# A change to a kernel

A Trainium2 kernel in Tile. Each change is traced through the code before it is run; then its result is given, and at the end why.

## The inputs

From the reference program:

~~~python
D_MODEL = 1024
BATCH = 1
SEQ = 1024
DEPTH = 1
DEC_BATCH = 1
DEC_SEQ = 256
PAST_LEN = 128
GRID_W = 64
N_HEADS = 8
HEAD_DIM = 64
ATTN_WIDTH = N_HEADS * HEAD_DIM
CONV_WIDTH = D_MODEL - ATTN_WIDTH
WIN_H_MAX = 8
WIN_W = 16
Q_COL_BLOCK = 16
K_COL_BLOCK = Q_COL_BLOCK + WIN_W
D_FF = 2816
PROJ_WIDTH = 3 * ATTN_WIDTH + 3 * CONV_WIDTH + 2 * D_MODEL
DEEPNORM_ALPHA = (2 * DEPTH) ** 0.25
DEEPNORM_BETA = (8 * DEPTH) ** -0.25
LN_EPS = 1e-5
kernel_name = 'hybrid_natten_shortconv_deepnorm_encoder'
_first_inputs = setup_inputs
_narrow_inputs = setup_inputs
~~~

The reference program's inputs, by name, type and shape:

~~~text
x_prompt: float32 [1, 1024, 1024]
x_sample: float32 [1, 256, 1024]
w_in: float32 [1, 1024, 5120]
b_in: float32 [1, 5120]
attn_rpb: float32 [1, 8, 15, 31]
sc_conv_w: float32 [1, 3, 512]
sc_conv_b: float32 [1, 512]
w_br_attn: float32 [1, 512, 1024]
w_br_conv: float32 [1, 512, 1024]
w_o: float32 [1, 1024, 1024]
b_o: float32 [1, 1024]
ln1_g: float32 [1, 1024]
ln1_b: float32 [1, 1024]
ffn_w_up: float32 [1, 1024, 5632]
ffn_b_up: float32 [1, 5632]
ffn_conv_w: float32 [1, 3, 5632]
ffn_conv_b: float32 [1, 5632]
ffn_w_down: float32 [1, 2816, 1024]
ffn_b_down: float32 [1, 1024]
ln2_g: float32 [1, 1024]
ln2_b: float32 [1, 1024]
~~~

## The kernel

This version passes the check below. Parts that the changes do not touch are left out, as marked.

~~~python
import math
from contextlib import ExitStack
import concourse.bass as bass
import concourse.tile as tile
from concourse import mybir
from concourse._compat import with_exitstack
from concourse.masks import make_identity
F32 = mybir.dt.float32
F32R = mybir.dt.float32r
BF16 = mybir.dt.bfloat16
AF = mybir.ActivationFunctionType
ALU = mybir.AluOpType
PSUM = bass.MemoryType.PSUM
DRAM = bass.MemoryType.DRAM
P = 128
D = 1024
NK = D // P
SEQS = (1024, 256)
T = sum(SEQS)
TP = SEQS[0]
NT = T // P
FFT = 22
NP = 4
ALPHA = 2.0 ** 0.25
EPS = 1e-5
QSCALE = 64 ** -0.5
BIG = 3.0e38
LAG_T, LAG_V = 5, 7
CHUNKS = ((0, 512), (512, 512), (1024, 256))
PARTS = (slice(0, TP), slice(TP, T))
V_BIN, V_BUP, V_CW, V_CB, V_SW, V_SB, V_G1, V_B1 = 0, 40, 84, 216, 260, 272, 276, 284
NV = 292
@with_exitstack
def encoder_kernel(ctx: ExitStack, tc: tile.TileContext, a: dict, y_prompt, y_sample):
    nc = tc.nc
    def pool(name, side="left", bufs=1, space=None):
        kw = {} if space is None else {"space": space}
        if space is None:
            kw["side"] = side
        return tc.alloc_tile_pool(name=name, bufs=bufs, reuse_waits="tile", **kw)
    ET = mybir.EngineType
    HALF, HT = T // 2, NT // 2
    const = pool("const")
    dram = ctx.enter_context(tc.tile_pool(name="dram", bufs=1, space=DRAM))
    def passes(out, ops, first=True, last=True):
        n = len(ops)
        for i, (l, r) in enumerate(ops):
            nc.tensor.matmul(out, lhsT=l, rhs=r, start=(first and i == 0), stop=(last and i == n - 1))
    def block_view(t, cs):
        if cs.start < TP:
            return t[:, :TP].rearrange("p (r c q) -> p c r q", r=16, c=8)[:, cs.start // P:cs.stop // P]
        return t[:, TP:T].rearrange("p (r c q) -> p c r q", r=4, c=8)
    def blocked(ap, cs):
        return ap.rearrange("p (c r q) -> p c r q", q=8, r=16 if cs.start < TP else 4)
    def diff(dst, p, q):
        nc.vector.tensor_tensor(dst, p, q, ALU.subtract)
    def split2(hi, lo, src):
        nc.scalar.copy(hi, src)
        diff(lo, src, hi.bitcast(F32))
    def split3(x, k, src):
        split2(*(o[:, k, :].rearrange("p (t c) -> p t c", c=P) for o in x), src)
    ORDER = (1, 2, 6, 7, 4, 5, 3)
    class Sevens:
        def __init__(self, seq, st, xops, uw, src, raw_tile, sum_tile, c_tile):
            self.seq, self.st, self.xops, self.uw, self.src = seq, st, xops, uw, src
            self.raw_tile, self.sum_tile, self.c_tile = raw_tile, sum_tile, c_tile
            self.pos = {ip: n for n, ip in enumerate(seq)}
            self.pairs = 1 + max(i for i, _ in seq)
            self.raws, self.sums, self.wops, self.slots, self.c, self.later = {}, {}, {}, {}, ({}, {}), {}
            self.done = set()
        def at_slot(self, n, f):
            self.later.setdefault(n, []).append(f)
        def run_slot(self, n):
            todo = self.later.get(n, [])
            while todo:
                todo.pop(0)()
        def load(self, i, g):
            if i < self.pairs:
                self.raws[i, g] = self.raw_tile(i, g)
                nc.sync.dma_start(out=self.raws[i, g], in_=self.src(i, g))
        def blocks(self, i):
            return [self.raws[i, g][:, c * 512:(c + 1) * 512] for g in range(2) for c in range(2)]
        def sums_a(self, i):
            if i < self.pairs:
                a11, a12, a21, a22 = self.blocks(i)
                self.sums[i] = self.sum_tile(i)
                nc.gpsimd.tensor_tensor(self.sums[i], a21, a22, ALU.add)
                nc.gpsimd.tensor_tensor(a21, a11, a21, ALU.subtract)
        def weights(self, n):
# ... lines 90 to 93 left out
            a11, a12, a21, a22 = self.blocks(i)
            src = {1: a11, 2: a12, 6: a11, 7: a21, 4: a22, 5: self.sums.get(i), 3: a22}[p]
            wh, wl = self.wops[n] = [self.uw.tile([P, 512], F32R, tag=tag, name=tag, bufs=3) for tag in ("uh", "ul")]
            split2(wh, wl, src)
            if p == 1:
                if i not in self.sums:
                    self.sums_a(i)
                nc.gpsimd.tensor_tensor(a11, self.sums[i], a11, ALU.subtract)
            if p == 4:
                nc.gpsimd.tensor_tensor(a22, a12, a11, ALU.subtract)
# ... lines 104 to 106 left out
        def product(self, n):
            ps = self.st[n % 4 // 2].tile([P, 2, 512], F32, tag="st", name="ps_x7")
            (wh, wl), (xh, xl) = self.wops.pop(n), self.xops[self.seq[n][1]]
            for h in range(2):
                xs = slice(h * 320, (h + 1) * 320)
                passes(ps[:, h, :320], [(l[:, k * P:(k + 1) * P], r[:, k, xs])
                                        for k in range(4) for l, r in ((wh, xh), (wh, xl), (wl, xh))])
            self.slots[n] = ps[:, :, :320]
        def evict(self, n):
            i, p = self.seq[n]
            ps = self.slots.pop(n)
            if p in (1, 7):
                self.c[p == 7][i] = self.c_tile(i, int(p == 7))
            e1, o1, e2, o2 = (c[i][:, h * HALF:(h + 1) * HALF].rearrange("p (b c) -> p b c", b=2) if i in c else None
                              for c in self.c for h in range(2))
            if p == 1:
                nc.scalar.copy(o1, ps)
            for d, q in {1: (), 2: ((e1, o1),), 6: ((o1, o1),), 7: ((o2, o1),), 4: ((e2, o2),), 5: ((o2, o2), (o1, o1)),
                         3: ((o1, o1),)}[p]:
                nc.vector.tensor_tensor(d, ps, q, ALU.add)
# ... lines 127 to 135 left out
    warm = vp.tile([P, 512], BF16, name="warm")
    nc.vector.memset(warm, 0.0)
    wps = pa.tile([P, 512], F32, tag="pa", name="ps_w")
    for n in range(8):
        nc.tensor.matmul(wps, lhsT=warm[:, :P], rhs=warm, start=True, stop=True)
    def pair_of(p, pl):
        return [p.tile([P, 4, HALF], F32R, name=f"x{part}{pl}") for part in "hl"]
# ... lines 143 to 145 left out
    for tag in ("uh", "ul"):
        uw.tile([P, 512], F32R, tag=tag, name=tag, bufs=3)
    def up_tile(tag, dt=F32):
        return up.tile([P, T], dt, tag=tag, name=tag, bufs={"c0": 2, "c1": 1, "o": 3, "wr": 2}[tag])
# ... lines 150 to 152 left out
    def xblock(k, h):
        return xr[k][:, h * HALF:(h + 1) * HALF].rearrange("p (t c) -> p t c", c=P)
    def load_x(k):
        raw = vp.tile([P, 512], F32, tag="raw", name="wvraw", bufs=2)
        wv[k] = [vp.tile([P, 512], F32R, name=f"wv{part}{k}") for part in "hl"]
        cuts = {0: (0, 256, HALF, T), 4: (0, HALF, T)}.get(k, (0, T))
        for c0, c1 in zip(cuts, cuts[1:]):
            nc.sync.dma_start(out=xr[k][:, c0:c1], in_=a["xT"][k * P:(k + 1) * P, c0:c1])
            if c0 == 0:
                nc.sync.dma_start(out=raw, in_=a["w_v"][k * P:(k + 1) * P, :])
            for b0, b1 in ((c0, c1),) if c1 - c0 < T else ((0, HALF), (HALF, T)):
                h = b0 // HALF
                hi, lo = (o[:, k % 4, b0 - h * HALF:b1 - h * HALF] for o in xops[plain[k // 4, h]])
                split2(hi, lo, xr[k][:, b0:b1])
                if b0 == 0:
                    split2(*wv[k], raw)
    def differ(k):
        b11, b12, b21, b22 = (xblock(k + r, h) for r in (0, 4) for h in range(2))
        diff(b12, b12, b11)
        diff(b22, b22, b12)
        diff(b11, b22, b11)
        diff(b21, b21, b22)
        split3(xops[6], k, b22)
    def v_mm(ps, t, k):
        (xh, xl), c = xops[plain[k // 4, t // HT]], slice(t % HT * P, (t % HT + 1) * P)
        passes(ps, [(xh[:, k % 4, c], wv[k][0]), (xl[:, k % 4, c], wv[k][0]), (xh[:, k % 4, c], wv[k][1])],
               first=(k == 0), last=(k == NK - 1))
    NPAIR = 18
    TILES = ([(j, 4 + j) for j in range(NP)] + [(12, 20), (13, 21), (16, 17), (14, 22), (15, 23), (18, 19)] +
# ... lines 182 to 184 left out
    pr7 = Sevens(seq, st, xops, uw, lambda i, g: a["w_in"][TILES[i][g]],
                 lambda i, g: uw.tile([P, 1024], F32, tag=f"ur{g}", name="ur", bufs=2),
                 lambda i: uw.tile([P, 512], F32, tag="us", name="us"),
                 lambda i, g: up_tile(f"c{g}"))
    v_dram = dram.tile([NT, P, 512], F32, name="v_dram")
    ps = {t: pa.tile([P, 512], F32, tag="pa", name="ps_v") for t in range(8)}
    KPAIRS = (0, 4, 1, 5, 2, 6, 3, 7)
    for n, k in enumerate(KPAIRS):
        load_x(k)
        for t in range(8):
# ... lines 195 to 200 left out
    vec = const.tile([P, NV], F32, name="vec")
    nc.sync.dma_start(out=vec, in_=a["vecs"])
    ident = const.tile([P, P], F32, name="ident")
    make_identity(nc, ident)
    def v(i):
        return vec[:, i:i + 1]
    qb = const.tile([P, NP], F32, name="qb")
# ... lines 208 to 211 left out
    t44 = const.tile([P, 2 * FFT], F32, name="t44")
    nw2 = const.tile([P, 2 * FFT], F32, name="nw2")
# ... lines 214 to 223 left out
    def wd_tile():
        return wdp.tile([P, 2, 512], F32, tag="wd", name="wd", bufs=2)
    vts = {}
    def v_out(t):
        vts[t // 2] = vts.get(t // 2) or wd_tile()
        vt = vts[t // 2][:, t % 2]
        nc.scalar.copy(vt, ps[t])
        nc.sync.dma_start(out=v_dram[t], in_=vt)
    for t in range(8):
        v_out(t)
    pr7.weights(2)
    for t in range(8, NT):
        ps[t] = pa.tile([P, 512], F32, tag="pa", name="ps_v")
# ... lines 237 to 246 left out
    qk_dram = dram.tile([2 * NP, 3, 2, 64, T], F32, name="qk_dram")
    yc_dram = dram.tile([NP, P, T], F32, name="yc_dram")
    sg_dram = dram.tile([2, NK, P, T], F32, name="sg_dram")
    cvs = {}
    def shift_add(c, src, w0, w2, seqs=(0, 1)):
        for j in seqs:
            s, n = j * TP, SEQS[j]
            nc.vector.scalar_tensor_tensor(c[:, s + 1:s + n], src[:, s:s + n - 1], w0, c[:, s + 1:s + n], ALU.mult, ALU.add)
            nc.vector.scalar_tensor_tensor(c[:, s:s + n - 1], src[:, s + 1:s + n], w2, c[:, s:s + n - 1], ALU.mult, ALU.add)
    def bias(f):
        return v(V_BIN + f)
    def post_qk(j, e):
        def begin(g):
            c = pr7.c[g][j]
            if g == 0:
                nc.vector.tensor_scalar(c, c, -QSCALE, qb[:, j:j + 1], ALU.mult, ALU.add)
            else:
                nc.vector.tensor_scalar(c, c, bias(4 + j), None, ALU.add)
            hi = up_tile("o", F32R)
            nc.scalar.copy(hi, c)
            keep(hi, ((0, 0),) if g == 0 else ((1, 0), (1, 1)))
            pr7.at_slot(e + 2 - g, lambda: low(g, c, hi))
        def low(g, c, hi):
            lo = up_tile("o", F32R)
            diff(lo, c, hi.bitcast(F32))
            keep(lo, ((0, 1),) if g == 0 else ((2, 0), (2, 1)))
        def keep(x, places):
            for m, half in places:
                for hh in range(2):
                    nc.sync.dma_start(out=qk_dram[2 * j + hh, m, half], in_=x[hh * 64:hh * 64 + 64, :].bitcast(F32))
# ... lines 277 to 280 left out
        def product(part):
            u, gc = pr7.c[0][i], pr7.c[1][i]
            if part == 0:
                nc.scalar.activation(u, u, AF.Identity, bias=bias(12 + ct))
                nc.scalar.activation(gc, gc, AF.Identity, bias=bias(20 + ct))
                cu.append(up_tile("o"))
            cs = PARTS[part]
            nc.vector.tensor_tensor(block_view(cu[0], cs), blocked(gc[:, cs], cs), blocked(u[:, cs], cs), ALU.mult)
        def middle():
            cvs[ct] = up_tile("o")
            nc.scalar.activation(cvs[ct], cu[0], AF.Identity, bias=v(V_SB + ct), scale=v(V_SW + 4 + ct))
        def taps(j):
            shift_add(cvs[ct], cu[0], v(V_SW + ct), v(V_SW + 8 + ct), (j,))
        for n, f in ((0, lambda: product(0)), (1, lambda: product(1)), (1, middle), (2, lambda: taps(0)), (3, lambda: taps(1))):
            pr7.at_slot(e + n, f)
    def post_conv_out(i, ct, e):
        def begin(g):
            c = pr7.c[g][i]
            nc.scalar.activation(c, c, AF.Identity, bias=bias(16 + ct + g))
            for cs in PARTS:
                nc.vector.tensor_tensor(blocked(c[:, cs], cs), blocked(c[:, cs], cs), block_view(cvs[ct + g], cs), ALU.mult)
            nc.sync.dma_start(out=yc_dram[ct + g], in_=c)
        pr7.at_slot(e - 1, lambda: begin(1))
        pr7.at_slot(e + 1, lambda: begin(0))
    def post_gates(i, e):
        def gate(g):
            c, f = pr7.c[g][i], TILES[i][g]
            nc.scalar.activation(c, c, AF.Sigmoid, bias=bias(f))
            nc.sync.dma_start(out=sg_dram[(f - 24) // NK, (f - 24) % NK], in_=c)
        pr7.at_slot(e - 1, lambda: gate(1))
        pr7.at_slot(e, lambda: gate(0))
    NS = len(seq)
    for i, (f, _) in enumerate(TILES):
        e = pr7.pos[i, 3] + 1
        if f < NP:
# ... lines 316 to 324 left out
    for p, n in ((7, 0), (4, 1), (5, 2)):
        for k in range(4):
            src = {7: xblock(k, 0), 4: xblock(k + 4, 0), 5: xblock(k, 1)}[p]
            pr7.at_slot(n, lambda p=p, k=k, src=src: split3(xops[p], k, src))
    ycf, staged, head, vals = [], {}, {}, {}
    def yc_load(j):
        ycf.append(up_tile("o" if j < 3 else "wr"))
        nc.sync.dma_start(out=ycf[j], in_=yc_dram[j])
    def yc_split(j, cs):
        split2(yc[0][:, j, cs], yc[1][:, j, cs], ycf[j][:, cs])
    def head_load(h):
        if h >= 2 * NP:
            return
        staged[h, "m"] = tb.tile([P, 3, P], F32, tag="mm", name="mm", bufs=1)
        nc.sync.dma_start(out=staged[h, "m"], in_=a["tab_p"][h].rearrange("r q d k -> (r q) d k"))
        staged[h, "s"] = tb.tile([P, 2, 256], F32, tag="ms", name="ms", bufs=1)
        nc.sync.dma_start(out=staged[h, "s"], in_=a["tab_s"][h])
    def head_tiles(h):
        if h < 2 * NP:
            head[h] = [kqp.tile([P, T], F32R, tag=n, name=n, bufs=2) for n in ("q2", "k2", "kl")]
            for m in (1, 0, 2):
                nc.gpsimd.dma_start(out=head[h][m], in_=qk_dram[h, m].rearrange("a p t -> (a p) t"))
    def head_tables(h, step):
# ... lines 348 to 350 left out
        if step < 2:
            lo, m0 = ((P, 384), (0, 640))[step]
            t = tb.tile([P, 256], F32, tag="te", name="te", bufs=4)
            nc.gpsimd.tensor_tensor(t, mk[:, m0:m0 + 256], mf[:, lo:lo + 256], ALU.subtract)
        elif step == 2:
            t = tb.tile([P, 384], F32, tag="ti", name="ti", bufs=2)
            nc.gpsimd.tensor_tensor(t, mk[:, 0:384], mf, ALU.subtract)
        else:
            t = tb.tile([P, 2, 256], F32, tag="ts", name="ts", bufs=2)
# ... lines 360 to 364 left out
    def v_load(j):
        if j < NP:
            staged["v", j] = at.tile([P, NT, P], F32, tag="vf", name="vf", bufs=2)
            nc.sync.dma_start(out=staged["v", j], in_=v_dram[:, :, j * P:(j + 1) * P].rearrange("t p c -> p t c"))
    def v_split(j, part):
        if j < NP:
            if part == 0:
                vals[j] = [staged["v", j]] + [at.tile([P, NT, P], F32R, tag=tag, name=tag, bufs=2) for tag in ("vh", "vl")]
            vf, vh, vl = vals[j]
            ts = (slice(0, 5), slice(5, NT))[part]
            split2(vh[:, ts], vl[:, ts], vf[:, ts])
    PER, NU = 3 * 3 * NP, 20
    raws, wbr, mc = {}, {}, []
    def w_load(d):
        if d < 2 * NK:
            raws[d] = wsm.tile([P, 512], F32, tag="wraw", name="wraw", bufs=2)
            nc.sync.dma_start(out=raws[d], in_=a["w_brc" if d < NK else "w_bra"][d % NK])
        if d < NK:
            mc.append(ring.tile([P, T], F32, tag="m", name="mc"))
            nc.sync.dma_start(out=mc[d], in_=sg_dram[1, d])
    def w_split(d):
        if d:
            wbr[d] = [wsm.tile([P, 512], F32R, tag=tag, name=tag, bufs=2) for tag in ("wh", "wl")]
        split2(*wbr[d], raws[d])
    NH = FFT // 2
    wd_dram = dram.tile([8, NH, P, 2, 512], F32, name="wd_dram")
    w5_dram = dram.tile([NH, P, 512], F32, name="w5_dram")
    quarters = {}
    def wd_load(i):
        rows = [up_tile("o" if i > 3 and i % 2 == 0 else "wr") for r in range(2)]
        for r, t in enumerate(rows):
            nc.sync.dma_start(out=t[:, :D], in_=a["w_down"][(i + r * NH) * P:(i + r * NH + 1) * P, :])
        quarters[i] = [t[:, c * 512:(c + 1) * 512] for t in rows for c in range(2)]
    def wd_step(i, step):
        b11, b12, b21, b22 = quarters[i]
        p, src, minuend, less = ((5, b11, b12, b11), (2, b21, None, None), (3, b22, None, None), (7, b12, b22, b12),
                                 (6, b11, b22, b11), (4, b11, b21, b11))[step]
        if minuend is not None:
            diff(src, minuend, less)
        if p == 5:
            nc.sync.dma_start(out=w5_dram[i], in_=src)
        else:
            wd = wd_tile()
            split2(wd[:, 0].bitcast(F32R), wd[:, 1].bitcast(F32R), src)
            nc.sync.dma_start(out=wd_dram[p, i], in_=wd)
    for i in range(NH):
        first, gap = (14 * (i + 1) + 4, 2) if i < 4 else (73 + (i - 4) * 13 // 2, 1)
        pr7.at_slot(first - 3, lambda i=i: wd_load(i))
# ... lines 413 to 417 left out
    for n in range(NS + 3):
# ... lines 419 to 426 left out
        if n == NS - 3:
# ... lines 428 to 436 left out
            def halves_tile(name):
                return [p.tile([P, NP, T], F32R, tag="g", name=name) for p in (gp_a, gp_b)]
            yc = halves_tile("yc")
            mk = tb.tile([P, 896], BF16, name="mk")
            mks = tb.tile([P, 2, 256], BF16, name="mks")
# ... lines 442 to 445 left out
            wbr[0] = [wsm.tile([P, 512], F32R, tag=tag, name=tag, bufs=2) for tag in ("wh", "wl")]
# ... lines 447 to 472 left out
    at.tile([P, T], F32, tag="yaf", name="yaf", bufs=NP)
    v_load(0)
    at.tile([P, 1920], F32, name="spare")
    zeros = at.tile([P, 512], BF16, name="zeros")
    nc.vector.memset(zeros, 0.0)
    pending = []
    def emptied():
        while pending:
            pending.pop(0)()
    def stream():
        for d in range(NK):
# ... lines 484 to 486 left out
            for c0, cn in CHUNKS:
                cs = slice(c0, c0 + cn)
                ps = ch.tile([P, 512], F32, tag="ch", name="ps_ch")
                ops = [op for k in range(NP) for op in branch_ops(wbr[d], yc, k, cs)]
                for i, (l, r) in enumerate(ops):
                    nc.tensor.matmul(ps[:, :cn], lhsT=l, rhs=r, start=(i == 0), stop=(i == len(ops) - 1))
                    if i < len(ops) - 1:
# ... lines 494 to 499 left out
    def branch_ops(w, x, k, cs):
        (wh, wl), ks = w, slice(k * P, (k + 1) * P)
        return [(wh[:, ks], x[0][:, k, cs]), (wh[:, ks], x[1][:, k, cs]), (wl[:, ks], x[0][:, k, cs])]
    filler, filled = stream(), [0]
    def fill(n):
        for _ in range(n):
            next(filler, None)
            filled[0] += 1
    probs, turned, yas, banks = {}, {}, {}, {}
    def scores(n):
# ... lines 510 to 513 left out
        s_ps = ps_s.tile([P, 384], F32, tag="s", name="s_ps")
        cq, ck = slice(c * P, (c + 1) * P), slice(b0 * P, b1 * P)
        passes(s_ps[:, :nk], [(q2[:, cq], k2[:, ck]), (q2[:, cq], kl[:, ck])])
        st = at.tile([P, 4], F32, tag="stat", name="stat", bufs=12)
        sp = at.tile([P, 384], F32, tag="sp", name="sp", bufs=LAG_T + 3)
# ... lines 519 to 521 left out
    def exponents(n):
        sp, b0, st, nk = probs[n]
        nc.scalar.activation(sp[:, :nk], sp[:, :nk], AF.Exp, bias=st[:, 0:1], scale=-1.0, accum_out=st[:, 1:2])
    def normalise(n):
        sp, b0, st, nk = probs[n]
        nc.vector.reciprocal(st[:, 2:3], st[:, 1:2])
        nc.gpsimd.tensor_tensor(sp[:, :nk], sp[:, :nk], st[:, 2:3].to_broadcast([P, nk]), ALU.mult)
    def reached(m):
        b = m % 10
        return range(max(b - 1, 0), min(b + 2, 8)) if b < 8 else range(8, 10)
    def turn(m):
        b, qs = m % 10, reached(m)
        lone = {3: 2, 4: 0}.get(b)
        t_ps = ps_t.tile([P, 384], F32, tag="t", name="t_ps")
        for i, c in enumerate(qs):
            sp, b0 = probs[m - b + c][:2]
            nc.tensor.transpose(t_ps[:, i * P:(i + 1) * P], sp[:, (b - b0) * P:(b - b0 + 1) * P], ident)
        i0, i1 = (0, len(qs)) if lone is None else (0, 2) if lone else (1, 3)
        cs = slice(i0 * P, i1 * P)
        ph = at.tile([P, 384], F32R, tag="ph", name="ph", bufs=3)
        pl = at.tile([P, 384], F32R, tag="pl", name="pl", bufs=3)
        nc.scalar.copy(ph[:, cs], t_ps[:, cs])
        nc.vector.tensor_tensor(pl[:, cs], t_ps[:, cs], ph[:, cs].bitcast(F32), ALU.subtract)
        pt = None
        if lone is not None:
            pt = at.tile([P, P], F32, tag="pt", name="pt", bufs=1)
            nc.vector.tensor_copy(pt, t_ps[:, lone * P:(lone + 1) * P])
        turned[m] = ph, pl, pt, lone, i0, i1
    def outputs(m):
# ... lines 551 to 554 left out
        def place(i, n):
            c = qs[i]
            return banks[c // 4][:, c % 4 * P:(c % 4 + n) * P]
        if b in (0, 3, 8):
            bank = ps_o.tile([P, 512], F32, tag="o", name="o_ps")
# ... lines 560 to 566 left out
        if b == 0 and hh == 0:
            yas[j] = at.tile([P, T], F32, tag="yaf", name="yaf", bufs=NP)
        hs = slice(hh * 64, hh * 64 + 64)
        done = {4: (0, 0, 512), 7: (1, 512, TP), 9: (2, TP, T)}.get(b)
        if done:
            g, c0, c1 = done
            nc.scalar.activation(yas[j][hs, c0:c1], banks[g][hs, :c1 - c0], AF.Identity, bias=vec[hs, V_BIN + 8 + j:V_BIN + 9 + j])
    units, total, FIRST, RAMP = NP * NU, NK * PER, 14, 5
    ya = None
    def ya_split(j, cs):
        split2(ya[0][:, j, cs], ya[1][:, j, cs], yas[j][:, cs])
    def upkeep(n):
        h, u = divmod(n + 10, 10)
# ... lines 580 to 591 left out
    for n in range(units + LAG_V):
# ... lines 593 to 618 left out
        elif ya is not None and pieces:
            pieces.pop(0)()
    for c0, cn in CHUNKS:
        ya_split(NP - 1, slice(c0, c0 + cn))
# ... lines 623 to 631 left out
    def x_tile(name):
        return xqa.tile([P, 4, HALF], F32R, tag="x", name=name, bufs=8)
# ... lines 634 to 637 left out
    def gates_in(d):
        if d < NK:
            merged[d] = [tmp.tile([P, T], F32, tag="ga", name="ga"), None]
            nc.sync.dma_start(out=merged[d][0], in_=sg_dram[0, d])
    def wo_load(n):
        half, kk = divmod(n, 4)
        src = a["w_o"][kk * 256:(kk + 1) * 256, half * 512:(half + 1) * 512].rearrange("(k p) c -> p k c", p=P)
        woraws[n] = wpool.tile([P, 2, 512], F32, tag="wraw", name="woraw", bufs=2)
        nc.sync.dma_start(out=woraws[n], in_=src)
    def wo_split(n, eng):
        half, kk = divmod(n, 4)
        if half == 0:
            wh, wl = (ring.tile([P, 2, 512], F32R, tag="m", name=n) for n in ("woh", "wol"))
        elif kk == 0:
            wh, wl = (wpool.tile([P, 2, 512], F32R, tag="wl", name=n, bufs=2) for n in ("woh", "wol"))
        else:
            wh, wl = (wx.tile([P, 2, 512], F32R, name=f"{n}{kk}") for n in ("woh", "wol"))
        nc.scalar.copy(wh, woraws[n])
        eng.tensor_tensor(wl, woraws[n], wh.bitcast(F32), ALU.subtract)
        wo[half].append((wh, wl))
    def bra(d, cs, ps, ks, first, last):
        passes(ps, [op for k in ks for op in branch_ops(wbr[NK + d], ya, k, cs)], first=first, last=last)
    def merge(d, cs, ps):
        ga, mf = merged[d]
        nc.vector.tensor_tensor(ga[:, cs], ps, ga[:, cs], ALU.mult)
        eng = nc.vector if d == NK - 1 else nc.gpsimd
        eng.tensor_tensor(block_view(mf, cs), blocked(ga[:, cs], cs), blocked(mc[d][:, cs], cs), ALU.add)
    def merge_end(d):
        mf = merged[d][1]
        for c0, c1 in ((0, HALF), (HALF, TP), (TP, T)):
            h, o = c0 // HALF, c0 // HALF * HALF
            split2(*(x[:, d % 4, c0 - o:c1 - o] for x in mx[h][d // 4]), mf[:, c0:c1])
    def bank():
        return cc.tile([P, 512], F32, tag="cc", name="ps_ch")
# ... lines 672 to 683 left out
    for d in range(NK):
        merged[d][1] = tmp.tile([P, T], F32, tag="mf", name="mf")
        for i, cs in enumerate(chunks):
            ps = early.get((d, cs.start))
            if ps is None:
# ... lines 689 to 710 left out
    yh = [p.tile([P, HT, D], F32, tag="g", name=n) for p, n in ((gp_a, "ya1"), (gp_b, "yb1"))]
    t7 = pool("t7", "right")
    wx = pool("wx", "right")
    bo = t7.tile([P, D], F32, name="bo")
    nc.scalar.dma_start(out=bo, in_=a["b_o"].to_broadcast([P, D]))
    x1_dram = dram.tile([NT, P, D], F32, name="x1_dram")
    h_dram = dram.tile([FFT, P, T], F32, name="h_dram")
    stats = [const.tile([P, 2, 6], F32, name=f"st{t}") for t in range(NT)]
    def yrow(t):
        return yh[t // HT][:, t % HT, :]
    def x_rows(t, cs):
        src, t0 = (a["x_prompt"], t) if t < 8 else (a["x_sample"], t - 8)
        return src[t0 * P:(t0 + 1) * P, cs]
    def lns_tile():
        return const.tile([P, 8], F32, tag="lns", name="lns", bufs=3)
    def ln_var(t, s):
        nc.vector.bn_aggr(s[:, 0:2], stats[t])
        nc.vector.tensor_scalar(s[:, 2:3], s[:, 1:2], EPS, None, ALU.add)
        nc.scalar.activation(s[:, 3:4], s[:, 2:3], AF.Sqrt)
    def ln_end(t, s, dst):
        mu, ve, r, e = s[:, 0:1], s[:, 2:3], s[:, 3:4], s[:, 4:5]
        nc.vector.reciprocal(r, r)
        nc.vector.tensor_scalar(e, r, r, ve, ALU.mult, ALU.mult)
        nc.vector.tensor_scalar(e, e, -0.5, 1.5, ALU.mult, ALU.add)
        nc.vector.tensor_tensor(r, r, e, ALU.mult)
        nc.vector.scalar_tensor_tensor(e, mu, -1.0, r, ALU.mult, ALU.mult)
        nc.scalar.activation(dst, yrow(t), AF.Identity, bias=e, scale=r)
        nc.scalar.dma_start(out=x1_dram[t], in_=dst)
    KORDER = (0, 4, 1, 5, 2, 6, 3, 7)
    def x1_step(k, t0, t1, rows=None):
        cn = (t1 - t0) * P
        pz = sm.tile([P, 512], F32, tag="sm", name="pz")
        for i, t in enumerate(range(t0, t1)):
            src = yrow(t) if rows is None else rows
            nc.tensor.transpose(pz[:, i * P:(i + 1) * P], src[:, k * P:(k + 1) * P], ident)
        nc.scalar.activation(yh[t0 // HT][:, t0 % HT:t0 % HT + t1 - t0, k * P:(k + 1) * P],
                             pz[:, :cn].rearrange("p (t c) -> p t c", c=P), AF.Identity, bias=v(V_B1 + k), scale=v(V_G1 + k))
    def wo_mm(ps, w, t, k):
        (wh, wl), (mh, ml) = w[k // 2], mx[t // HT][k // 4]
        c = slice(t % HT * P, (t % HT + 1) * P)
        passes(ps, [(mh[:, k % 4, c], wh[:, k % 2, :]), (ml[:, k % 4, c], wh[:, k % 2, :]), (mh[:, k % 4, c], wl[:, k % 2, :])],
               first=(k == 0), last=(k == NK - 1))
    xops = {}
    def xsplit(p, k, src):
        split3(xops[p], k, src)
    B = {(r, c): [yh[c][:, :, (4 * r + k) * P:(4 * r + k + 1) * P] for k in range(4)] for r in range(2) for c in range(2)}
    after = {2: (0, 3), 4: (3, 5), 7: (5, 8), 8: (8, 9)}
# ... lines 758 to 760 left out
    early = [sm.tile([P, 512], F32, tag="sm", name="ps_o") for t in range(2)]
# ... lines 762 to 765 left out
    for t, half in [(0, 0), (1, 0), (0, 1), (1, 1)] + [(t, half) for t in range(2, NT) for half in range(2)]:
        cs = slice(half * 512, (half + 1) * 512)
        xb = t7.tile([P, 512], F32, tag="xb", name="xb", bufs=2)
# ... lines 769 to 772 left out
        else:
            ps = big.tile([P, 512], F32, tag="big", name="ps_o")
            for k in range(NK):
                wo_mm(ps, wo[half], t, k)
                if fill:
                    fill.pop(0)()
        if t == 9 and half == 0:
            for k in range(4):
                diff(B[0, 1][k][:, 0:3, :], B[0, 1][k][:, 0:3, :], B[0, 0][k][:, 0:3, :])
        if t == NT - 1 and half == 1:
            break
# ... lines 784 to 804 left out
    first_raws = xqb.tile([P, 4 * HALF], F32, tag="x5h", name="ur")
    xops[5] = [None, xqb.tile([P, 4, HALF], F32R, name="xl5")]
    xops[4] = [xqb.tile([P, 4, HALF], F32R, name=f"x{part}4") for part in "hl"]
    t2 = xqb.tile([P, 4, HALF], F32, tag="x3h", name="t2")
    spare = xqb.tile([P, 4 * HALF], F32, tag="x3l", name="spare")
# ... lines 810 to 812 left out
    def raw_tile(i, g):
        return (first_raws[:, i * 1024:(i + 1) * 1024] if i < 2 and g == 0 else
                uw.tile([P, 1024], F32, tag=f"ur{g}", name="ur", bufs=2))
    def sum_tile(i):
        return spare[:, D + i * 512:D + (i + 1) * 512] if i < 2 else uw.tile([P, 512], F32, tag="us", name="us")
    def c_tile(i, g):
        if g == 0 and i == FFT - 1:
            return last_c
        return (uw, up)[g].tile([P, T], F32, tag="c", name="c", bufs=2)
# ... lines 822 to 826 left out
    def conv(i, g):
        f, c = i + g * FFT, (c1, c2)[g].pop(i)
        w0, w2 = cw[0][:, f:f + 1], cw[2][:, f:f + 1]
        o = obuf[:, (2 * i + g) % 4, :] if i < FFT - 2 else up.tile([P, T], F32, tag="o", name="o", bufs=2)
        nc.scalar.activation(o, c, AF.Identity, bias=beff[:, f:f + 1], scale=cw[1][:, f:f + 1])
        def taps(s, n):
            nc.vector.scalar_tensor_tensor(o[:, s + 1:s + n], c[:, s:s + n - 1], w0, o[:, s + 1:s + n], ALU.mult, ALU.add)
            nc.vector.scalar_tensor_tensor(o[:, s:s + n - 1], c[:, s + 1:s + n], w2, o[:, s:s + n - 1], ALU.mult, ALU.add)
        def ends():
            taps(TP, T - TP)
            e0, e2 = o[:, 0:T:TP], o[:, TP - 1:T:T - TP]
            nc.vector.tensor_scalar(e0, e0, nw0[:, f:f + 1], None, ALU.add)
            nc.vector.tensor_scalar(e2, e2, nw2[:, f:f + 1], None, ALU.add)
        return o, lambda: taps(0, TP), ends
    def gated(i, o, u):
        nc.scalar.activation(o, o, AF.Gelu_apprx_tanh)
        nc.gpsimd.tensor_tensor(o, o, u, ALU.mult)
        nc.sync.dma_start(out=h_dram[i], in_=o)
    def value_conv(i, e):
        u, body, ends = conv(i, 1)
        at_slot(e, body)
        at_slot(e, lambda: gate_conv(i, e, u))
        at_slot(e + 1, ends)
    def gate_conv(i, e, u):
        o, body, ends = conv(i, 0)
        at_slot(e + 1, body)
        at_slot(e + 2, ends)
        at_slot(e + 2, lambda: gated(i, o, u))
    def first_conv():
        (o, body, ends), (u, u_body, u_ends) = conv(0, 0), conv(0, 1)
        for n, f in ((13, body), (14, ends), (14, u_body), (15, u_ends), (15, lambda: gated(0, o, u))):
            at_slot(n, f)
    at_slot(13, first_conv)
    at_slot(16, lambda: value_conv(1, 16))
    for i in range(2, FFT):
        at_slot(pos[i, 3], lambda i=i: value_conv(i, pos[i, 3] + 1))
        at_slot(pos[i, 1] - 4, lambda i=i: sums_a(i))
    def t2_of(k):
        return t2[:, k, :].rearrange("p (t c) -> p t c", c=P)
    def differ(p, k):
        if p == 6:
            diff(B[0, 1][k][:, 3:5, :], B[0, 1][k][:, 3:5, :], B[0, 0][k][:, 3:5, :])
            diff(t2_of(k), B[1, 1][k], B[0, 1][k])
        elif p == 7:
            diff(B[0, 0][k], t2_of(k), B[0, 0][k])
        elif p == 4:
            diff(B[1, 0][k], B[1, 0][k], t2_of(k))
    def form(p, part):
        src = {6: t2_of, 7: lambda k: B[0, 0][k], 4: lambda k: B[1, 0][k], 5: lambda k: B[0, 1][k], 3: lambda k: B[1, 1][k]}[p]
        if part == 0 and p == 5:
            xops[5][0] = xqb.tile([P, 4, HALF], F32R, tag="x5h", name="xh5")
        if part == 0 and p == 3:
            xops[3] = [xqb.tile([P, 4, HALF], F32R, tag=f"x3{c}", name=f"x{c}3") for c in "hl"]
        for f, k in (((differ, 0), (differ, 1), (xsplit, 0), (differ, 2), (xsplit, 1)), ((differ, 3), (xsplit, 2), (xsplit, 3)))[part]:
            f(p, k, *([src(k)] if f is xsplit else []))
    for j, p in enumerate((6, 7, 4, 5, 3)):
        for part in range(2):
            at_slot(2 * j + 1 + part, lambda p=p, part=part: form(p, part))
    DORDER = (1, 7, 5, 6, 4, 2, 3)
    ND, WLOOK = 7 * NH, 6
    a11, hraws, wraws, hs, ws, ahead = {}, {}, {}, {}, {}, [0, 0]
    def ring_tile(tag):
        shape, dt, bufs = {"hr": ([P, HALF], F32, 8), "wd": ([P, 2, 512], F32R, 7), "fd": ([P, 2, HALF], F32R, 7)}[tag]
        return dwa.tile(shape, dt, tag=tag, name=tag, bufs=bufs)
    def kept(k):
        a11[k] = a11.get(k) if k in a11 else dwa.tile([P, HALF], F32, name=f"a11_{k}")
        return a11[k]
    def dn_load(q):
        p, k = DORDER[q // NH], q % NH
        if p in (1, 5):
            wraws[q] = ring_tile("hr")[:, :512]
            nc.sync.dma_start(out=wraws[q], in_=a["w_down"][k * P:(k + 1) * P, :512] if p == 1 else w5_dram[k])
        part = {1: (0, 0), 7: (0, 1), 5: (1, 1), 4: (1, 1), 2: (1, 0)}.get(p)
        if part:
            hraws[q] = kept(k) if p == 1 else dsum[:, k, :] if p == 7 else ring_tile("hr")
            nc.sync.dma_start(out=hraws[q], in_=h_dram[k + part[0] * NH][:, part[1] * HALF:(part[1] + 1) * HALF])
    def dn_loads(q):
        while ahead[0] < ND and ahead[0] <= q + (3 if DORDER[ahead[0] // NH] == 5 else 5):
            dn_load(ahead[0])
            ahead[0] += 1
    def dn_weights(q):
        if q < ND and DORDER[q // NH] not in (1, 5):
            ws[q] = ring_tile("wd")
            nc.gpsimd.dma_start(out=ws[q], in_=wd_dram[DORDER[q // NH], q % NH])
    def dn_prep(q):
        p, k = DORDER[q // NH], q % NH
        raw, s = hraws.pop(q, None), dsum[:, k, :]
        if p == 7:
            raw = ring_tile("hr")
            diff(raw, a11[k], s)
        if p == 5:
            nc.vector.tensor_tensor(s, s, raw, ALU.add)
        if p == 6:
            diff(s, s, a11[k])
        if p in (1, 5):
            ws[q] = ring_tile("wd")
            split2(ws[q][:, 0], ws[q][:, 1], wraws.pop(q))
        hs[q] = ring_tile("fd")
        split2(hs[q][:, 0], hs[q][:, 1], s if p in (5, 6, 3) else raw)
        if p == 2:
            diff(s, raw, s)
        dn_loads(q)
    def dn_next():
        if ahead[1] < ND:
            dn_prep(ahead[1])
            ahead[1] += 1
    for g in range(2):
        for i in range(2):
            up_load(i, g)
    up_weights(0)
    nc.vector.tensor_tensor(yrow(t)[:, cs], ps, yrow(t)[:, cs], ALU.add)
    nc.vector.bn_stats(stats[t][:, half, :], yrow(t)[:, cs])
    s = lns_tile()
    ln_var(NT - 1, s)
    up_weights(1)
    ln_end(NT - 1, s, row9)
    up_weights(2)
    for n in range(NS + 3):
        if n < NS - 2:
            product(n)
        up_weights(n + 2 + (n == 0))
        if n == 1:
            for k in KORDER:
                x1_step(k, NT - 1, NT, row9)
            big.release()
            sm.release()
            st.append(pool("st1", bufs=2, space=PSUM))
        if n == 13:
            obuf = gp_b.tile([P, 4, T], F32, tag="g", name="o4")
        if n == pos[FFT - 1, 1]:
            dnraw = gp_b.tile([P, HT, D], F32, tag="g", name="dnraw")
            last_c = dnraw[:, 3:5, :].rearrange("p a b -> p (a b)")[:, :T]
        if n <= 6:
            run_slot(n)
        if n == 6:
            gp_a.release()
            up = pool("up", "right")
        if 0 < n <= NS:
            evict(n - 1)
        if n == NS - 3:
            product(n + 1)
            product(n + 2)
            uw.release()
            xqb.release()
            xqa.release()
            dwa = pool("dwa")
            first = ring_tile("hr")
            for k in range(3):
                kept(k)
            for tag in ("wd", "fd"):
                ring_tile(tag)
            for k in range(3, NH):
                kept(k)
            dsum = dwa.tile([P, NH, HALF], F32, name="dsum")
            dn_loads(0)
        if NS - 3 < n <= NS:
            dn_next()
        if n == NS:
            dn_next()
        run_slot(n)
        if n > NS:
            dn_next()
    up.release()
    for p in reversed(st):
        p.release()
    dp = pool("dp", bufs=8, space=PSUM)
    dy = pool("dy", "right")
    gr, br = dnraw[:, 3, :], dnraw[:, 4, :]
    g2, b2 = gr, br
    ys = [dy.tile([P, D], F32, name=f"y{t}") for t in range(NT)]
    ss = [dy.tile([P, 8], F32, name=f"ss{t}") for t in range(NT)]
    zs, rest = {}, {}
    L, R = slice(0, 512), slice(512, D)
    def z_tile(name):
        return dy.tile([P, D], F32, tag="z", name=name, bufs=5)
    def row_load(dst, n):
        nc.scalar.dma_start(out=dst, in_=a[n].to_broadcast([P, D]))
    def residual(dst, c):
        nc.vector.tensor_tensor(dst, dst, gr[:, c], ALU.mult)
        nc.vector.tensor_tensor(dst, dst, br[:, c], ALU.add)
    def add(dst, p, q):
        nc.vector.tensor_tensor(dst, p, q, ALU.add)
    def add_sum(t, half, q):
        cs = (L, R)[half]
        if t < HT - 1 or t >= HT:
            nc.vector.tensor_tensor_reduce(out=ys[t][:, cs], in0=ys[t][:, cs], in1=q, scale=1.0, scalar=0.0,
                                           op0=ALU.add, op1=ALU.add, accum_out=ss[t][:, 6 + half:7 + half])
        else:
            add(ys[t][:, cs], ys[t][:, cs], q)
            nc.vector.bn_stats(stats[t][:, half, :], ys[t][:, cs])
    def dn_mm(ps, q, t, first, last):
        (fh, fl), wt, ts_ = (hs[q][:, 0], hs[q][:, 1]), ws[q], slice(t * P, (t + 1) * P)
        passes(ps, [(fh[:, ts_], wt[:, 0]), (fl[:, ts_], wt[:, 0]), (fh[:, ts_], wt[:, 1])], first=first, last=last)
    def dn_evict(p, t, ps):
        (c11, c12), (c21, c22) = ((ys[u][:, L], ys[u][:, R]) for u in (t, t + HT))
        if p in (1, 7, 5):
            nc.scalar.copy({1: c12, 7: c21, 5: c22}[p], ps)
        if p == 1:
            add(c11, c11, ps)
        if p == 6:
            add(c12, c12, ps)
        if p == 4:
            add_sum(t + HT, 0, ps)
        if p in (2, 3):
            add_sum(t, int(p == 3), ps)
    beside = {}
    def at_step(n, f):
        beside.setdefault(n, []).append(f)
    def rows_in():
        bd = z_tile("bd")
        for dst, name in ((gr, "ln1_g"), (br, "ln1_b"), (bd, "b_down")):
            row_load(dst, name)
        rest["bd"] = bd
    def rows_scaled():
        nc.vector.tensor_scalar(gr, gr, ALPHA, None, ALU.mult)
        nc.vector.scalar_tensor_tensor(br, br, ALPHA, rest["bd"], ALU.mult, ALU.add)
    def left_in(t):
        nc.sync.dma_start(out=ys[t][:, L], in_=x1_dram[t][:, L])
    def right_in(t):
        rest[t] = dnraw[:, 0:3, :].rearrange("p a b -> p (a b)")[:, t * 512:(t + 1) * 512]
        nc.sync.dma_start(out=rest[t], in_=x1_dram[t][:, R])
    def row_in(t):
        rest[t] = z_tile("yr")
        nc.sync.dma_start(out=rest[t], in_=x1_dram[t])
    def sums(t, part):
        (c11, c12), (c21, c22) = ((ys[u][:, L], ys[u][:, R]) for u in (t, t + HT))
        if part == 0:
            add(c21, c21, c12)
            add(c12, c12, c22)
        elif part == 1:
            add(c22, c22, c21)
            add(c21, c21, rest[t + HT][:, L])
            add_sum(t + HT, 1, rest[t + HT][:, R])
        else:
            add(c12, c12, rest[t])
    def second_norm(t, part):
        if part == 0:
            zs[t] = z_tile("z")
            mean(t)
        else:
            var(ss[t])
            for _ in rstd(ss[t]):
                pass
            finish(t, slice(0, CUT))
            finish_pool(t, slice(CUT, D))
            store(t, slice(0, D))
    at_step(0, rows_in)
    at_step(4, rows_scaled)
    at_step(40, lambda: (row_load(g2, "ln2_g"), row_load(b2, "ln2_b")))
    for t in range(HT):
        u = t + HT
        for n, f in ((2 + t, lambda t=t: left_in(t)), (6 + t, lambda t=t: residual(ys[t][:, L], L)),
                     (12 + 2 * t, lambda u=u: row_in(u)), (16 + 2 * t, lambda u=u: residual(rest[u], slice(0, D))),
                     (26 + 2 * t, lambda t=t: right_in(t)), (30 + 2 * t, lambda t=t: residual(rest[t], R)),
                     (44 + 2 * t, lambda t=t: sums(t, 0)), (45 + 2 * t, lambda t=t: sums(t, 1)),
                     (55 + 2 * t, lambda t=t: sums(t, 2)),
                     (56 + 3 * t, lambda u=u: second_norm(u, 0)), (58 + 3 * t, lambda u=u: second_norm(u, 1))):
            at_step(n, f)
    def centre(t, c, eng):
        if eng is nc.vector:
            eng.scalar_tensor_tensor(zs[t][:, c], ys[t][:, c], ss[t][:, 0:1], g2[:, c], ALU.subtract, ALU.mult)
        else:
            nc.scalar.activation(zs[t][:, c], ys[t][:, c], AF.Identity, bias=ss[t][:, 5:6])
            eng.tensor_tensor(zs[t][:, c], zs[t][:, c], g2[:, c], ALU.mult)
    def finish(t, c):
        nc.vector.scalar_tensor_tensor(zs[t][:, c], zs[t][:, c], ss[t][:, 3:4], b2[:, c], ALU.mult, ALU.add)
    def finish_pool(t, c):
        nc.scalar.activation(zs[t][:, c], zs[t][:, c], AF.Identity, scale=ss[t][:, 3:4])
        nc.gpsimd.tensor_tensor(zs[t][:, c], zs[t][:, c], b2[:, c], ALU.add)
    def store(t, c):
        dst, t0 = (y_prompt, t) if t < 8 else (y_sample, t - 8)
        nc.sync.dma_start(out=dst[t0 * P:(t0 + 1) * P, c], in_=zs[t][:, c])
    def mean(t):
        s = ss[t]
        nc.vector.tensor_scalar(s[:, 0:1], s[:, 6:7], s[:, 7:8], 1.0 / D, ALU.add, ALU.mult)
        nc.vector.tensor_scalar(s[:, 5:6], s[:, 0:1], -1.0, None, ALU.mult)
        nc.scalar.activation(zs[t], ys[t], AF.Square, bias=s[:, 5:6], accum_out=s[:, 1:2])
        centre(t, slice(0, D), nc.gpsimd)
    def var(s):
        nc.vector.tensor_scalar(s[:, 2:3], s[:, 1:2], 1.0 / D, EPS, ALU.mult, ALU.add)
        nc.scalar.activation(s[:, 3:4], s[:, 2:3], AF.Sqrt)
    def rstd(s):
        ve, r, e = s[:, 2:3], s[:, 3:4], s[:, 4:5]
        yield nc.vector.reciprocal(r, r)
        yield nc.vector.tensor_scalar(e, r, r, ve, ALU.mult, ALU.mult)
        yield nc.vector.tensor_scalar(e, e, -0.5, 1.5, ALU.mult, ALU.add)
        yield nc.vector.tensor_tensor(r, r, e, ALU.mult)
    CUT = 768
    def token(t, ps):
        end = t == HT - 1
        zs[t] = z_tile("z")
        if t > 0:
            var(ss[t - 1])
        if t > 1:
            finish(t - 2, slice(0, CUT))
            store(t - 2, slice(0, D))
        chain = rstd(ss[t - 1]) if t > 0 else iter(())
        if end:
            for _ in chain:
                pass
        dn_evict(3, t, ps)
        next(chain, None)
        if not end:
            mean(t)
        for _ in chain:
            pass
        if 0 < t < HT - 1:
            finish_pool(t - 1, slice(CUT, D))
    DEEP = 6
    banks = [dp.tile([P, 512], F32, tag="dn", name="ps_dn") for m in range(8)]
    for n, p in enumerate(DORDER):
        ps = [banks[(5 * n + t + 4) % 8] for t in range(HT)]
        tail = DEEP if p == 3 else 0
        for k in range(NH - tail):
            q = n * NH + k
            for t in range(HT):
                dn_mm(ps[t], q, t, k == 0, k == NH - 1)
            dn_next()
            dn_weights(q + WLOOK)
            for f in beside.get(q, ()):
                f()
        for t in range(HT):
            if tail:
                for k in range(NH - tail, NH):
                    dn_mm(ps[t], n * NH + k, t, False, k == NH - 1)
                token(t, ps[t])
            else:
                dn_evict(p, t, ps[t])
    s = ss[t]
    nc.vector.bn_aggr(s[:, 0:2], stats[t])
    nc.vector.tensor_scalar(s[:, 5:6], s[:, 0:1], -1.0, None, ALU.mult)
    nc.vector.tensor_scalar(s[:, 2:3], s[:, 1:2], EPS, None, ALU.add)
    finish_pool(t - 1, slice(512, D))
    store(t - 1, slice(512, D))
    nc.scalar.activation(s[:, 3:4], s[:, 2:3], AF.Sqrt)
    centre(t, slice(640, D), nc.gpsimd)
    centre(t, slice(0, 640), nc.vector)
    chain = rstd(s)
    next(chain)
    next(chain)
    finish(t - 1, slice(0, 512))
    store(t - 1, slice(0, 512))
    for _ in chain:
        pass
    finish_pool(t, slice(640, D))
    finish(t, slice(0, 640))
    store(t, slice(0, 640))
    store(t, slice(640, D))
    every.__exit__(None, None, None)
    for p in (dy, gp_b, dwa, const, dp):
        p.release()
def _masks():
    import numpy as np
    import ml_dtypes
    def col_ok(q, k):
        s = np.clip(q - 8, 0, 48)
        return (k >= s) & (k < s + 16)
    def win(c, b0, b1):
        q = 8 * c + np.arange(8)
        k = 8 * np.arange(b0, b1)[:, None] + np.arange(8)
        return col_ok(q[:, None, None], k)
    rs = np.clip(np.arange(16) - 4, 0, 8)
    row = (np.arange(16) >= rs[:, None]) & (np.arange(16) < rs[:, None] + 8)
    parts = []
    for c, b0, b1 in ((1, 0, 3), (0, 0, 2), (7, 6, 8)):
        ok = row[:, None, None, :, None] & win(c, b0, b1)[None, :, :, None, :]
        parts.append(np.where(ok, 0.0, BIG).reshape(P, -1))
    ms = np.full((4, 4, 8, 2, 8, 4, 8), BIG)
    for f in range(2):
        for cb in range(4):
            c = 4 * f + cb
            b0, b1 = max(c - 1, 0), min(c + 2, 8)
            ok = win(c, b0, b1)
            ms[cb, :, :, f, b0:b1] = np.where(ok, 0.0, BIG)[None, :, :, None, :]
    return (np.concatenate(parts, axis=1).astype(ml_dtypes.bfloat16),
            ms.reshape(P, 2, 256).astype(ml_dtypes.bfloat16))
def kernel(**inputs):
    import numpy as np
    import concourse.bacc as bacc
    from concourse.bass_utils import run_bass_kernel_spmd
    i = {k: np.asarray(x) for k, x in inputs.items()}
    x_p, x_s = i["x_prompt"][0], i["x_sample"][0]
    def cols(x):
        return x.reshape(-1, P).T
    vecs = np.concatenate([
        cols(i["b_in"][0]), cols(i["ffn_b_up"][0]),
        *(cols(i["ffn_conv_w"][0, t]) for t in range(3)), cols(i["ffn_conv_b"][0]),
        *(cols(i["sc_conv_w"][0, t]) for t in range(3)), cols(i["sc_conv_b"][0]),
        cols(i["ln1_g"][0]), cols(i["ln1_b"][0])], axis=1)
    def blocks(x):
        return x.reshape(-1, 8, 8, D).transpose(1, 0, 2, 3).reshape(-1, D)
    def wtiles(w, nk):
        return w.reshape(nk, P, -1, P).transpose(2, 1, 0, 3).reshape(-1, P, nk * P)
    flat = np.pad(i["attn_rpb"][0], ((0, 0), (8, 8), (0, 0))).reshape(8, -1)
    rows, e = np.arange(16), np.arange(8)
    tab = flat[:, 7 + 31 * np.arange(31)[:, None, None, None] - e[:, None, None] + e[:, None] + 8 * np.arange(3)]
    mask_p, mask_s = _masks()
    short = tab[:, 15 - rows[:4, None] + rows[:4]].transpose(0, 1, 3, 5, 2, 4).reshape(8, 32, 3, 32)
# ... lines 1225 to 1247 left out
    aps = {k: nc.dram_tensor(f"in_{k}", x.shape, mybir.dt.from_np(x.dtype), kind="ExternalInput").ap()
           for k, x in arrays.items()}
    outs = [nc.dram_tensor(f"out_{n}", (s, D), F32, kind="ExternalOutput").ap() for n, s in enumerate(SEQS)]
# ... lines 1251 to 1255 left out
~~~

## The check

Each version is built for the chip and then run in the instruction-level simulator with its race detector on. The run must end, and the outputs must be finite and agree with the reference within bounds. A version can fail by a data race, a semaphore race, a deadlock, NaN or inf, wrong values, a read of memory that it has not written, or a refusal by the build. The simulator fills memory that was never written with NaN and refuses most reads of bytes that still belong to an earlier tile. Tile gives a tile its slot at its first write; tiles of one tag take their slots in the order in which the code first writes them, while other ready work may be reordered; a deadlock over slots is found when the kernel is built. The race detector takes semaphore waits and drains, with what follows from them, as order. Queue order serves between TensorE's matmuls and transposes, except in the row-tile case below; on another engine it does not order a compute instruction's write after an earlier compute instruction's read, whatever the distance. It also counts as data races, when nothing orders them, two engines on one PSUM bank and 32-partition quadrant, reads included; two matmuls from different row tiles of one tiling mode into one bank and quadrant; and two Pool instructions in which different Q7 cores both read or both write the same 16 partitions, the cores being counted from each operand's start partition. A wait on an engine's compute instruction covers its earlier compute instructions. Most reads of SBUF or PSUM bytes last written under another tensor's name are refused, padding included.

## Change 1, to the kernel above

~~~diff
--- before.py
+++ after.py
@@ -908,7 +908,7 @@
         if q < ND and DORDER[q // NH] not in (1, 5):
             ws[q] = ring_tile("wd")
             nc.gpsimd.dma_start(out=ws[q], in_=wd_dram[DORDER[q // NH], q % NH])
-    def dn_prep(q):
+    def dn_high(q):
         p, k = DORDER[q // NH], q % NH
         raw, s = hraws.pop(q, None), dsum[:, k, :]
         if p == 7:
@@ -918,18 +918,27 @@
             nc.vector.tensor_tensor(s, s, raw, ALU.add)
         if p == 6:
             diff(s, s, a11[k])
+        src = s if p in (5, 6, 3) else raw
         if p in (1, 5):
             ws[q] = ring_tile("wd")
-            split2(ws[q][:, 0], ws[q][:, 1], wraws.pop(q))
+            nc.scalar.copy(ws[q][:, 0], wraws[q])
         hs[q] = ring_tile("fd")
-        split2(hs[q][:, 0], hs[q][:, 1], s if p in (5, 6, 3) else raw)
+        nc.scalar.copy(hs[q][:, 0], src)
+        low[q] = src
+        dn_loads(q)
+    def dn_low(q):
+        p, src = DORDER[q // NH], low.pop(q)
+        if p in (1, 5):
+            diff(ws[q][:, 1], wraws.pop(q), ws[q][:, 0].bitcast(F32))
+        diff(hs[q][:, 1], src, hs[q][:, 0].bitcast(F32))
         if p == 2:
-            diff(s, raw, s)
-        dn_loads(q)
+            diff(dsum[:, q % NH, :], src, dsum[:, q % NH, :])
+    low = {}
     def dn_next():
-        if ahead[1] < ND:
-            dn_prep(ahead[1])
-            ahead[1] += 1
+        for n, f in enumerate((dn_high, dn_low)):
+            if 0 <= ahead[1] - n < ND:
+                f(ahead[1] - n)
+        ahead[1] += 1
     for g in range(2):
         for i in range(2):
             up_load(i, g)
@@ -1079,8 +1088,9 @@
                      (12 + 2 * t, lambda u=u: row_in(u)), (16 + 2 * t, lambda u=u: residual(rest[u], slice(0, D))),
                      (26 + 2 * t, lambda t=t: right_in(t)), (30 + 2 * t, lambda t=t: residual(rest[t], R)),
                      (44 + 2 * t, lambda t=t: sums(t, 0)), (45 + 2 * t, lambda t=t: sums(t, 1)),
-                     (55 + 2 * t, lambda t=t: sums(t, 2)),
-                     (56 + 3 * t, lambda u=u: second_norm(u, 0)), (58 + 3 * t, lambda u=u: second_norm(u, 1))):
+                     (56 + 2 * t, lambda t=t: sums(t, 2)),
+                     ((55, 58, 61, 66, 69)[t], lambda u=u: second_norm(u, 0)),
+                     ((57, 60, 63, 68, 70)[t], lambda u=u: second_norm(u, 1))):
             at_step(n, f)
     def centre(t, c, eng):
         if eng is nc.vector:
@@ -1147,6 +1157,7 @@
                 f()
         for t in range(HT):
             if tail:
+                dn_next()
                 for k in range(NH - tail, NH):
                     dn_mm(ps[t], n * NH + k, t, False, k == NH - 1)
                 token(t, ps[t])
~~~

### Trace

1. The diff, hunk by hunk.
 - `dn_prep` becomes `dn_high(q)` (sums, high parts, `dn_loads(q)`) and `dn_low(q)` (low parts, plus the p == 2 update of `dsum`). A dict `low` is new. Tags `hr` (8 bufs), `wd` (7) and `fd` (7) are involved.
 - `dn_next` runs `dn_high(ahead[1])`, then `dn_low(ahead[1] - 1)`, and always counts up.
 - `beside`: `sums(t, 2)` moves to 56+2t, `second_norm` part 0 to 55, 58, 61, 66, 69 and part 1 to 57, 60, 63, 68, 70. This touches `ys`, `ss` and tag `z` (5 bufs).
 - The tail of p == 3 calls `dn_next()` before each t.

2. Does every low part exist before its matmul? Calls before the down loop are n = NS-2, NS-1, NS (3), one more at `n == NS`, then NS+1 and NS+2, six in all. They run high 0..5 and low 0..4. In the main loop, `dn_mm` of q precedes the call that does high(q+6) and low(q+5). At q = 0 lows 0..4 exist; at q = 40 lows up to 44 exist. The matmul of q needs only low(q), which leaves four spare.

3. The end: ND = 77. The p == 3 part loops k = 0..4, so q = 66..70. At q = 70 the counter is 76, giving high(76) and low(75), and it becomes 77. Is low(76) lost? The first tail call finds `0 <= 77 < 77` false and `0 <= 76 < 77` true, so `dn_low(76)` runs ahead of the t = 0 matmuls that read `hs[76][:, 1]`. The next four calls have 78-1 = 77 and upward and do nothing. At the start, 0-1 = -1 is rejected by `0 <=`. Both ends are covered.

4. Names. `low = {}` is in the kernel's scope; the earlier `def low(g, c, hi)` is local to `post_qk`. The dict exists before the first call of `dn_next`. `wraws[q]` is read in high and popped only in low. `n` and `f` in `dn_next` are its own locals, so the outer `n`, `t` and `f` are kept. The bracket count of the new tuples balances.

5. Is a source changed between high and low? Between high(q) and low(q) stands only high(q+1) and the beside work.
 - p in (5, 6, 3): src is `dsum[:, k, :]`; high(q+1) touches k+1, or k = 0 after k = 10. The same k returns 11 steps later.
 - p == 1: src is `a11[k]`, written once by its load.
 - p == 7: `hraws.pop` yields the dsum slice, but `raw = ring_tile("hr")` replaces it, and `low[q]` holds that new tile.
 - p == 2: low(55..65) does `diff(dsum, src, dsum)`. low(65), k = 10, comes in the call with high(66), k = 0, while high(76) is the reader of k = 10. high(66) reads k = 0, updated by low(55).
 The value `raw - s` is formed as before, after the lo diff.

6. The `hr` ring: hr tiles now live one step longer, and `dn_loads(q)` runs before low(q-1). Does the count exceed 8?
 - p == 1, high(1): w0, w1, w2..w6 are 7.
 - boundary at high(21): raw20, raw21, w22, h22, w23, h23, w24, h24 are 8. When raw21 is written, raw20 and four loads are live, so it is the sixth.
 - high(22): raw21, w22, w23, h23, w24, h24, w25, h25 are 8, because h22 had its last read in the add of high(22), before `dn_loads(22)`.
 - high(27): w26, w27 and the pairs of 28, 29, 30 are 8.
 - p == 4, high(50): raws 49, 50 and 51..55 are 7. p == 2 is alike; p 6 and 3 take none.
 The placeholder `first` is never written, so it takes no slot. Would a wait on low(q-1) close a cycle if the ring were tighter? In the p == 5 stretch the waiting instruction is a sync-queue load for q+3, and low(q-1) needs only data already loaded, so nothing comes back to that load.

7. The `fd` and `wd` rings. hs[q+6] is first written after the matmuls of q are in the code; live are q..q+6, seven tiles, and it takes the slot of q-1, whose matmuls are finished earlier in code. The later write of half 1 goes to the same tile. `ws` stays in q order: p 1 and 5 in high(q+6), the others through `dn_weights(q + 6)` right after. Positions of first writes are unchanged, so no new order of slots arises.

8. Operands. The copies and diffs are those of `split2`: ScalarE copy into F32R, VectorE subtract in SBUF with `bitcast(F32)`. No new PSUM access appears. The Trainium skill's VectorE page warns that same-engine read-after-write needs a semaphore; these all go through tiles, whose accesses are tracked, high to low included.

9. Do the norms start too early? `second_norm(5, 0)` at q = 55 reads `ys[5]` and `ss[5]` columns 6 and 7. Column 7 comes from `sums(0, 1)` at 45. Column 6 comes from `add_sum(t + HT, 0, ps)` in the p == 4 eviction, run after q = 54 and before any beside work of 55. For u = 6..9 the steps 58, 61, 66, 69 are later still, and `sums(4, 1)` is at 53. Part 1 follows part 0 each time: 57, 60, 63, 68, 70.

10. Are all steps reached? The loop visits q up to 70 only. The latest keys are 69 and 70, and `sums(4, 2)` is 64. `sums(t, 2)` adds `rest[t]`, a `dnraw` slice loaded at 26+2t and scaled at 30+2t, into c12. The p == 6 eviction of c12 is after q = 43, and `dn_evict(3, ...)` sums it only in the tail. g2 and b2 load at 40, after the residual of 38.

11. Tag `z`: bd, five yr, five z, then z0..z4 of the tokens. yr tiles are last read at 45..53, before z5..z9 at 55..69. Token z0 takes the slot of z5, stored at 57, and z4 that of z9, stored at 70. `mean` writes the whole tile before it is read. Five slots are enough with no read left behind.

12. Weighing. Nothing found stays open. The riskiest change is the longer life of `hr` tiles, exactly 8 of 8 in the p == 5 stretch, covered because h(q) is last read before `dn_loads(q)`. Next is the final low part, covered by the tail's `dn_next()`. The values are computed by the same operations. The forecast is that it passes.

Verdict before the run: it passes the check (chance of passing: 92 in 100).

### Result

The version passed the check. It also gave the right result on a Trainium2 chip.

## Why change 1 passed

A near version read memory that it had not written, or went out of bounds:

~~~text
RuntimeError: Attempt to read data for sbuf tensor fd_16163 (id: 1787) accessed memory that's potentially conflicting with
  - fd_15984 (line 890, id: 1771)
~~~

From that version to this one:

~~~diff
--- before.py
+++ after.py
@@ -1158,4 +1158,5 @@
         for t in range(HT):
             if tail:
+                dn_next()
                 for k in range(NH - tail, NH):
                     dn_mm(ps[t], n * NH + k, t, False, k == NH - 1)
~~~

The easiest place to break is the last trip. `dn_next` now does `dn_high(ahead[1])` and then `dn_low(ahead[1] - 1)`, so low parts trail by one call. Six calls come before the down loop and 71 inside it (q = 0..70). The 77th call runs `dn_high(76)` and `dn_low(75)`, and leaves the counter at 77. `dn_low(76)` is still owed, and the tail's `dn_mm` for q = 76 reads `hs[76][:, 1]`. The added `dn_next()` in `if tail:` pays it before the t = 0 tail matmuls: 77 - 1 = 76 passes `< ND`. The next four calls do nothing.

The near version lacks only that line. Its tile for q = 76 had its high half written, which gave it a slot; with `"fd"` at 7 bufs that slot was q = 69's. The low half therefore still held the older tile's bytes. The message reports a read of `fd_16163` conflicting with `fd_15984`, both `fd` tiles. It names no q, so the pair 76 and 69 is likely rather than shown.

The deciding rule, that most reads of bytes still belonging to an earlier tile are refused, comes from the check and the message. The count comes from the code. On a chip, the near version would likely multiply by a stale low half; not run.

The trace in hindsight. Step 3 decided it: it found the owed call ("Is low(76) lost?") and the tail call that makes it, before the t = 0 matmuls. The near run confirms that this was the real hazard. Step 12 ranked the `hr` ring first and the final low part second; the near version broke at the latter. The `hr` counts recount as stated: 7 at high(1), 8 at high(21), high(22) and high(27), 7 at high(50). The build and run settle the doubt about those full slots, and the chip result supports the values. One sentence of step 5 is false: between high(q) and low(q) stands not only high(q+1) and the beside work, but also low(q-1), with matmuls, evictions and `dn_weights`. This is harmless: low(q-1) writes only the low halves of q-1 and, for p == 2, the `dsum` slice of q-1, which is not the source of q. No step rested on left-out lines.

To carry over. When a per-item preparation is split into two stages that trail by one call, count the calls to the last item and check that one extra call completes its second stage before the first read of it.
